# A change to a kernel

A Trainium2 kernel in raw Bass. Each change is traced through the code before it is run; then its result is given, and at the end why.

## The inputs

From the reference program:

~~~python
D_MODEL = 1024
BATCH = 1
SEQ = 256
DEPTH = 2
HEAD_DIM = 64
N_Q_HEADS = 8
N_KV_HEADS = 2
GQA_GROUP = N_Q_HEADS // N_KV_HEADS
ATTN_WIDTH = N_Q_HEADS * HEAD_DIM
KV_WIDTH = N_KV_HEADS * HEAD_DIM
QKV_COLS = ATTN_WIDTH + 2 * KV_WIDTH
CONV_WIDTH = D_MODEL - ATTN_WIDTH
IN_COLS = QKV_COLS + 3 * CONV_WIDTH
D_FF = 2752
BLOCK = 128
WINDOW = 128
N_BUCKETS = 32
MAX_DISTANCE = 128
GRID_W = 64
ROPE_THETA = 10000.0
SHORT_K = 3
HYENA_EMB = 33
HYENA_FILTER_WIDTH = 64
HYENA_MIN_DECAY = math.log(1e-2) / 0.3
HYENA_MAX_DECAY = math.log(1e-2) / 1.5
EPS = 1e-6
NEG_INF = -1e30
N_EVEN = (DEPTH + 1) // 2
N_ODD = DEPTH // 2
DEPTH_2 = 1
MEM_LEN = 256
LRU_WIDTH = 512
LRU_BLOCKS = 8
LRU_BLOCK = LRU_WIDTH // LRU_BLOCKS
CONV_WIDTH_2 = 4
LRU_C = 8.0
MLA_HEADS = 8
QK_NOPE = 64
QK_ROPE = 32
QK_HEAD = QK_NOPE + QK_ROPE
V_DIM = 64
Q_LORA = 256
KV_LORA = 128
MLA_WIDTH = MLA_HEADS * V_DIM
Q_BLOCK = 128
MIX_WIDTH = LRU_WIDTH + MLA_WIDTH
OFF_Y = LRU_WIDTH
MEM_HEADS = 4
def setup_inputs(seed=0):
    out = dict(first_inputs(seed))
    for name, value in second_inputs(seed + 1).items():
        if name != "x":
            out[name + "_2"] = value
    return out
def setup_inputs(seed=0):
    import zlib
    import numpy as np
    out = dict(_drawn_inputs(seed))
    spreads = {}
    factors = {'rel_table': 3.23,
     'norm_g': 3.282,
     'a_qk_g': 8.0,
     'a_sink': 8.0,
     'b_conv_b': 7.248,
     'c_qk_g': 8.0,
     'd_conv_b': 4.168,
     'd_f_b1': 4.389,
     'd_f_b2': 4.673,
     'd_f_b3': 3.906,
     'd_f_freq': 7.364,
     'lru_b_a_2': 64.0,
     'lru_b_i_2': 64.0,
     'q_a_norm_2': 2.679,
     'mla_q_norm_2': 3.827,
     'mla_k_norm_2': 2.885,
     'mem_attn_norm_2': 8.0,
     'mem_norm_2': 8.0,
     'mem_q_norm_2': 8.0,
     'mem_k_norm_2': 8.0,
     'ffn_conv_b_2': 64.0,
     'lru_conv_b_2': 3.65,
     'lru_out_norm_2': 4.334,
     'mla_out_norm_2': 4.944,
     'ffn_norm_2': 8.0}
    for name, (base, spread) in spreads.items():
        noise = np.random.default_rng([zlib.crc32(name.encode()), seed]).standard_normal(out[name].shape)
        drawn = base * np.exp(spread * noise) if base else spread * noise
        out[name] = __import__('jax').numpy.asarray(drawn.astype(out[name].dtype))
    for name, factor in factors.items():
        out[name] = (out[name] * factor).astype(out[name].dtype)
    return out
~~~

## The kernel

This version passes the check below. Parts that the changes do not touch are left out, as marked.

~~~python
import math
import numpy as np
import concourse.bass as bass
from concourse import mybir
ACT = mybir.ActivationFunctionType
ALU = mybir.AluOpType
AXX = mybir.AxisListType.X
F32 = mybir.dt.float32
F32R = mybir.dt.float32r
I32 = mybir.dt.int32
P = 128
S = 256
D = 1024
KD = D // P
HD = 64
NFF = 22
UNIT = 8 * P
ITEM = 3 * UNIT
MOD_COLS = ITEM // KD
# ... lines 20 to 26 stand in the diff
NPROJ = 19
EPS = 1e-6
# ... lines 29 to 34 left out
    at, out = 0, {}
# ... lines 36 to 39 left out
PARAM, N_PARAM = columns([
# ... lines 41 to 46 left out
    ("eps", 1), ("inv", 1), ("halfpi", 1)])
CONST, N_CONST = columns([
    ("ones", P), ("ident", P), ("ind2", 8 * 16), ("ind1", 8 * 16), ("indt", 8 * P), ("swap", P), ("swap96", P), ("krsel", P),
# ... lines 50 to 56 stand in the diff
    def ffn(f):
        for c in range(NFF + 1):
            names = [("w1", f, c), ("w3", f, c)] if c < NFF else []
# ... lines 60 to 70 stand in the diff
        proj(f"win{l}", 19)
        proj(f"wout{l}", 8)
        ffn(2 * l + 1)
# ... lines 74 to 80 left out
ITEMS, UNITS = stream_plan()
# ... lines 82 to 84 left out
ITEM_AT = {name: i for i, (name, _) in enumerate(ITEMS)}
# ... lines 86 to 91 left out
class Signals:
    def __init__(self, nc, known):
        self.nc, self.known, self.now, self.sems, self.found = nc, known, {}, {}, {}
    def sem(self, family):
        if family not in self.sems:
            self.sems[family] = self.nc.alloc_semaphore(family)
        return self.sems[family]
    def mark(self, family, *key, n=1):
        self.now[family] = self.now.get(family, 0) + n
        assert (family, key) not in self.found, (family, key)
        self.found[family, key] = self.now[family]
        return self.sem(family), n
    def at(self, family, *key):
        if self.known is not None:
            return self.sem(family), self.known[family, key]
        return self.sem(family), 1
def build(nc, stream, param_d, const_d, bias_d, filter_d, x_d, mem_d, pos_d, out_d, known):
    sig = Signals(nc, known)
    mark, at = sig.mark, sig.at
    def sb(name, cols, dt=F32):
        return nc.alloc_sbuf_tensor(name, [P, cols], dt)
    ring = sb("ring", RING * ITEM)
    WH = sb("WH", PARTS * UNIT, F32R)
    WL = sb("WL", PARTS * UNIT, F32R)
    par, con = sb("par", N_PARAM), sb("con", N_CONST)
# ... lines 117 to 119 left out
    XH, XL = chunks("XH", KD, F32R), chunks("XL", KD, F32R)
    SQ = chunks("SQ", KD)
    MIX = chunks("MIX", KD)
    PR = sb("PR", NPROJ * PW)[:, :].rearrange("p (c t) -> p c t", t=PW)
    pr_flat = PR.rearrange("p c t -> p (c t)")
    scr = sb("scr", 2 * ITEM)
    KF = sb("KF", 2 * 2 * 512)[:, :].rearrange("p (a f c) -> p a f c", a=2, f=2)
    knorm, cond = sb("knorm", 8), sb("cond", 8)
    acc_mod = sb("acc_mod", 2 * MOD_COLS)[:, :].rearrange("p (a n) -> p a n", a=2)
    modv = sb("modv", 144)
# ... lines 130 to 146 stand in the diff
    mix_flat = MIX.rearrange("p c t -> p (c t)")
    line = mix_flat[0:8, N_BIAS:N_BIAS + 512]
# ... lines 149 to 152 left out
    def prm(name, i=0, n=1, rows=P):
        a = PARAM[name][0] + i
        return par[0:rows, a:a + n]
# ... lines 156 to 166 left out
    def slot(name):
        i = PLACE[name] % RING
# ... lines 169 to 177 stand in the diff
        last = {}
        for u, (_, item, _) in enumerate(UNITS):
            if item == name:
                last[low_engine(u)] = (f"low_{low_engine(u)}", u)
        return list(last.values())
# ... lines 183 to 188 stand in the diff
        if name[0] == "wmo":
            return "product", "wmo", 2 * name[1] + 1
        return "product", *name
# ... lines 192 to 194 left out
    def part(which, u, k, m=P):
        return which[:, (u % PARTS) * UNIT + k * m:(u % PARTS) * UNIT + (k + 1) * m]
    def part_all(which, u):
        return which[:, (u % PARTS) * UNIT:(u % PARTS + 1) * UNIT]
    def low_of(u):
        return f"low_{low_engine(u)}", u
# ... lines 201 to 209 left out
    NORMS = {}
# ... lines 211 to 222 left out
    def normed(k, c):
        return ("normed" if "out" in NORMS[k] else "norm_low"), k, c
# ... lines 225 to 228 left out
    HEADS = {
# ... lines 230 to 252 left out
    PROJ = {name: dict(n=n, kc=KD, per=1) for name, n in
# ... lines 254 to 256 left out
    def copied(name, j):
        if name in RESID:
            return "x_added", name, j
        return ("act_copied" if j % 2 == 0 else "dve_copied"), name, j
# ... lines 261 to 263 left out
    def proj_dst(name, j):
        return V[:, :, 0:P] if name in ("win0", "win1") and j == 6 else PR[:, j, body]
# ... lines 266 to 282 left out
    def up_units(f, c):
# ... lines 284 to 305 stand in the diff
                        for w in item_read(WEIGHTS[i - RING]):
# ... lines 307 to 314 stand in the diff
                    sp.dma_start(mix_flat[0:32, 0:N_BIAS], bias_d).then_inc(*mark("bias_in", n=16))
                    sp.dma_start(posi, pos_d.partition_broadcast(P)).then_inc(*mark("pos_in", n=16))
                if name == ("ffn", 0, 12):
# ... lines 318 to 330 stand in the diff
                    sp.dma_start(memt, mem_d).then_inc(*mark("mem_in", n=16))
            for m in range(KD):
                sp.wait_ge(*at("x_added", "ffn4", m))
                sp.dma_start(out_d[:, m, :], X[:, m, :]).then_inc(*mark("out_stored", m, n=16))
            sp.wait_ge(*at("out_stored", KD - 1))
        @block.tensor
        def _(pe):
            reader = {}
            def take(b, *who):
                if b in reader:
                    pe.wait_ge(*at(*reader[b]))
# ... lines 342 to 353 stand in the diff
                    pe.wait_ge(*at("squared", k, c))
                    for t in range(2):
# ... lines 356 to 390 stand in the diff
                        pe.matmul(out(m), part(WH, u, m), GH[:, c % 2, :], start=(c == 0 and m % 2 == 0), stop=False,
                                  skip_group_check=True)
# ... lines 393 to 399 stand in the diff
                    if c < NFF:
# ... lines 401 to 407 stand in the diff
                        take(6, "line_ready")
                        pe.matmul(bank[6][0:8, :], bst("rel_table", 32), bst("onehot", 32), start=True, stop=True)\
# ... lines 410 to 417 stand in the diff
                    take(6, "net_arg", i)
                    pe.wait_ge(*(at("net_layer", i - 1) if i else at("filter_in")))
                    lhs = fst(f"w{i + 1}", rows=33 if i == 0 else 64)
                    rhs = fst("z", rows=33) if i == 0 else net[0:64, 2, :]
                    pe.matmul(bank[6][0:64, 0:S], lhs, rhs, start=True, stop=True).then_inc(*mark("net_product", i))
# ... lines 423 to 436 left out
                if 16 <= c < 20:
                    a, f = (c - 16) // 2, c % 2
                    take(6 + f, "spectrum", a, f)
                    pe.wait_ge(*at("even_odd"))
                    for t in range(2):
# ... lines 442 to 475 stand in the diff
                take(6, "head_root", k)
# ... lines 477 to 481 left out
            def head_spread(k):
                N = HEADS[k]
# ... lines 484 to 500 left out
            def attention(a, waits):
                A = ATT[a]
                n = len(A["heads"])
                def scores(h):
                    hd = A["heads"][h]
                    take(4 + h % 2, *(("scored", a, h) if A["sink"] else ("exped", a, h)))
                    if h == 0:
                        for w in waits:
# ... lines 509 to 515 left out
                for h in range(n):
# ... lines 517 to 525 left out
                    per = P // A["dv"]
# ... lines 527 to 530 left out
                    for u in range(2):
# ... lines 532 to 545 stand in the diff
                    attention("a", [("head_normed", "a", 5)])
                else:
# ... lines 548 to 565 left out
                    for c in range(4):
# ... lines 567 to 570 left out
                                             cst("ci" if a2 == 0 else "si", f * S, S), start=(i == 0), stop=(i == 3))
# ... lines 572 to 582 stand in the diff
                for g in range(2):
# ... lines 584 to 594 left out
            pe.wait_ge(*landed(("mla", 0)))
            pe.wait_ge(*at(*normed("cq", 1)))
# ... lines 597 to 601 left out
            pe.wait_ge(*at(*normed("ckv", 0)))
# ... lines 603 to 614 left out
            rope("mk")
# ... lines 616 to 624 stand in the diff
                    if what:
                        pe.wait_ge(*(at("high", u) if what == "high" else at(*low_of(u))))
                    for t in range(2):
                        if i == 0 and what == "high":
                            take(4 + t, "mv_copied", t)
                        for k in range(2):
                            kk = 2 * i + k
                            last = pe.matmul(bank[4 + t], x[:, kk, t * P:(t + 1) * P], part(which, u, k, 512),
                                             start=(kk == 0 and what == "high"), stop=(kk == 7 and what == "low"),
                                             skip_group_check=True)
# ... lines 635 to 649 stand in the diff
                    act.wait_ge(*landed(UNITS[u][1]))
                    if u >= PARTS:
# ... lines 652 to 657 stand in the diff
                    act.wait_ge(*at(*w))
                sq_read.append(("stat_sum", k) if "out" in N else ("norm_low", k, N["n"] - 1))
                for c in range(N["n"]):
                    for w in waits(c):
# ... lines 662 to 667 stand in the diff
                width = {2: 256, 1: 128, 4: 512, 8: 1024}[N["n"]]
                act.activation(small[:, 20:22], bank[6][:, 0:2], ACT.Sqrt, bias=prm("eps"), scale=1.0 / width)\
                    .then_inc(*mark("stat_root", k))
                if "out" in N:
                    return
                for c in range(N["n"]):
                    act.wait_ge(*at("scaled", k, c))
                    o = XH[:, N["at"] + c, :]
                    if N["shift"] is None:
                        ins = act.activation(o, SQ[:, c, :], ACT.Copy)
                    else:
                        ins = act.activation(o, SQ[:, c, :], ACT.Identity, bias=N["shift"][:, c:c + 1])
                    ins.then_inc(*mark("norm_high", k, c))
            def added(stage):
                return lambda c: [("x_added", stage, c)]
            def ffn(f):
                split_to(up_units(f, 0)[1])
                for c in range(NFF):
                    act.wait_ge(*at("ffn_up", f, c))
# ... lines 687 to 736 left out
            def copies(name, dst, ahead=PARTS, between=lambda j: None):
                n = PROJ[name]["n"]
                u0 = first_unit(name)
                split_to(u0)
                for j in range(n):
                    if j % 2 == 0:
                        act.wait_ge(*at("product", name, j))
                        act.activation(dst(j), src_of(name, j), ACT.Copy).then_inc(*mark("act_copied", name, j))
                    split_to(min(u0 + j + PARTS, u0 + n - 1 + ahead))
                    between(j)
# ... lines 747 to 751 left out
            def head_squares(k, waits):
                N = HEADS[k]
# ... lines 754 to 765 left out
            def attention(a):
                A = ATT[a]
# ... lines 768 to 782 left out
                for h in range(n):
# ... lines 784 to 790 left out
                    per = P // A["dv"]
# ... lines 792 to 860 left out
            for t in range(2):
                act.wait_ge(*at("mv_used", 3))
                act.activation(V[:, t, :], bank[4 + t], ACT.Copy).then_inc(*mark("mv_copied", t))
# ... lines 864 to 874 left out
        def _(pool):
            for u in range(len(UNITS)):
                if low_engine(u) == "pool":
                    pool.wait_ge(*at("high", u))
# ... lines 879 to 881 left out
        def _(dve):
            steps, cursor = [0], [0]
            def link(ins):
                steps[0] += 1
                ins.then_inc(*mark("dve_step", steps[0]))
                dve.wait_ge(*at("dve_step", steps[0]))
            def split_to(last):
                while cursor[0] <= min(last, len(UNITS) - 1):
                    u = cursor[0]
                    if low_engine(u) == "dve":
                        dve.wait_ge(*at("high", u))
# ... lines 893 to 895 left out
            def reduce_angle(x, k, *done):
                link(dve.tensor_scalar(k, x, 1.0 / (2 * math.pi), MAGIC, ALU.mult, ALU.add))
                link(dve.tensor_scalar(k, k, MAGIC, None, ALU.subtract))
                for p in TWO_PI:
# ... lines 900 to 912 stand in the diff
                def low(c):
                    dve.wait_ge(*at("norm_high", k, c))
                    xl, xh = XL[:, N["at"] + c, :], XH[:, N["at"] + c, :].bitcast(F32)
                    if N["shift"] is None:
                        ins = dve.tensor_tensor(xl, SQ[:, c, :], xh, ALU.subtract)
                    else:
                        ins = dve.scalar_tensor_tensor(xl, SQ[:, c, :], N["shift"][:, c:c + 1], xh, ALU.add, ALU.subtract)
                    ins.then_inc(*mark("norm_low", k, c))
                for c in range(n):
# ... lines 922 to 931 stand in the diff
                dve.tensor_tensor(modv[:, 3 * i:3 * i + 3], bank[7][:, 0:3], prm("b_mod", 3 * i, 3), ALU.add)\
                    .then_inc(*mark("mod_added", i))
                if i in in_done:
                    l, k = in_done[i]
                    dve.wait_ge(*at("mod_added", i))
                    dve.scalar_tensor_tensor(adav[:, 3 * l + k, 0, :], mod_cols(l, k, 1), 1.0,
                                             prm("norm_g", (3 * l + k) * 8, 8), ALU.add, ALU.mult)\
                        .then_inc(*mark("ada_in", l, k))
                if i in gate_done:
                    l, k = gate_done[i]
                    dve.wait_ge(*at("mod_added", i))
# ... lines 943 to 949 stand in the diff
                for k in range(1, KD - 1):
                    link(dve.scalar_tensor_tensor(a, w[:, k, :], cond[:, k:k + 1], a, ALU.mult, ALU.add))
                dve.scalar_tensor_tensor(a, w[:, KD - 1, :], cond[:, KD - 1:KD], a, ALU.mult, ALU.add)\
                    .then_inc(*mark("mod_acc", i))
# ... lines 954 to 959 left out
            def conv(o, src, first, taps, w, b, last=None):
                tap = lambda k: src[:, first + k:first + k + S]
                link(dve.tensor_scalar(o, tap(0), w(0), b, ALU.mult, ALU.add))
                for k in range(1, taps):
                    ins = dve.scalar_tensor_tensor(o, tap(k), w(k), o, ALU.mult, ALU.add)
                    if k < taps - 1 or last is None:
                        link(ins)
# ... lines 967 to 973 stand in the diff
                    dve.memset(small[:, 0:1], 0.0).then_inc(*mark("gu_pads"))
                for c in range(NFF):
# ... lines 976 to 993 left out
                    if c >= 2:
                        dve.wait_ge(*at("ffn_down", f, c - 2))
                    link(dve.tensor_copy(GH[:, c % 2, :], G32))
# ... lines 997 to 1005 stand in the diff
                    if f == 2:
# ... lines 1007 to 1023 stand in the diff
                    dve.wait_ge(*at("line_sum"))
# ... lines 1025 to 1052 left out
            def filter_step(c):
# ... lines 1054 to 1072 left out
                if c == 14:
                    dve.tensor_tensor(eo[:, 1], h_dec[:, 0], h_dec[:, 1], ALU.subtract).then_inc(*mark("even_odd"))
# ... lines 1075 to 1077 left out
            def copies(name, dst, ahead=PARTS, between=lambda j: None):
                n = PROJ[name]["n"]
                u0 = first_unit(name)
                split_to(u0)
                for j in range(n):
                    if j % 2 == 1:
                        dve.wait_ge(*at("product", name, j))
                        dve.tensor_copy(dst(j), src_of(name, j)).then_inc(*mark("dve_copied", name, j))
                    split_to(min(u0 + j + PARTS, u0 + n - 1 + ahead))
                    between(j)
            def resid(name, gate):
                u0, per = first_unit(name), PROJ[name]["per"]
                split_to(u0 + PARTS - 1)
                for m in range(KD):
                    dve.wait_ge(*at("product", name, m))
# ... lines 1093 to 1098 stand in the diff
                dve.wait_ge(*at("head_root", k))
                dve.reciprocal(hrstd[o:o + 16, :], hstd[o:o + 16, :]).then_inc(*mark("head_rstd", k))
# ... lines 1101 to 1114 left out
            def attention(a):
                A = ATT[a]
                n = len(A["heads"])
                per = P // A["dv"]
# ... lines 1119 to 1137 left out
                def low(c):
                    if a == "m":
                        return
                    dve.wait_ge(*at("mixed", a, c))
                    dve.tensor_tensor(XL[:, c, :], bank[c % 4][:, 0:S], XH[:, c, :].bitcast(F32), ALU.subtract)\
                        .then_inc(*mark("low_att", a, c))
                maxima(0)
                for h in range(n):
# ... lines 1146 to 1156 left out
                    if h > 0 and h % per == 0:
                        low(h // per - 1)
                low(n // per - 1)
# ... lines 1160 to 1169 stand in the diff
                if l == 0:
                    dve.wait_ge(*at("line_out"))
                    def gated_conv(j):
                        c = j - 15
                        dve.wait_ge(*at("act_copied", name, j - j % 2))
                        dve.wait_ge(*at("dve_copied", name, j - 1 + j % 2))
                        link(dve.tensor_tensor(PR[:, 11 + c, body], PR[:, 11 + c, body], PR[:, j, body], ALU.mult))
# ... lines 1177 to 1189 stand in the diff
                else:
                    def short_conv(j):
                        dve.wait_ge(*at(*copied(name, j)))
# ... lines 1193 to 1199 left out
                    for f in range(2):
                        dve.wait_ge(*at("z_spectrum", f))
                        zc, zs = bank[2 * f], bank[2 * f + 1]
                        kc, ks = KF[:, 0, f, :], KF[:, 1, f, :]
# ... lines 1204 to 1212 left out
                    for c in range(4):
                        link(dve.tensor_scalar(X1[:, c, :], X1[:, c, :], prm("skip", c), None, ALU.mult))
                        dve.wait_ge(*at("conv_sum", c))
                        dve.scalar_tensor_tensor(X1[:, c, :], bank[c][:, 0:S], knorm[:, c:c + 1], X1[:, c, :],
# ... lines 1217 to 1225 stand in the diff
                resid(f"wout{l}", adav[:, 3 * l + 1, 1, :])
                norm(("sub", l, 2))
# ... lines 1228 to 1232 left out
            def first_conv(j):
                if j < 4:
                    dve.wait_ge(*at(*copied("win2", j)))
# ... lines 1236 to 1302 left out
def put(out, table, name, value, i=0):
# ... lines 1304 to 1306 left out
def constants():
    con = np.zeros((P, N_CONST), np.float32)
# ... lines 1309 to 1362 left out
def lay_out(i):
# ... lines 1364 to 1390 left out
    con, bi, fi = constants()
# ... lines 1392 to 1406 left out
    def proj(name, w, per=3):
        a = chunked(w)
        for k in range(0, a.shape[1], per):
            blocks[name, k // per] = a[:, k:k + per]
# ... lines 1411 to 1428 left out
    blocks["mla", 0] = np.concatenate([tiled(f["w_uq_2"][0]), uk.reshape(P, -1), ukv[:, :, 64:].reshape(P, -1)], 1)
# ... lines 1430 to 1436 left out
    stream = np.zeros((len(ITEMS), P, ITEM), np.float32)
# ... lines 1438 to 1456 left out
~~~

## The check

Each version is built for the chip and then run in the instruction-level simulator with its race detector on. The run must end, and the outputs must be finite and agree with the reference within bounds. A version can fail by a data race, a semaphore race, a deadlock, NaN or inf, wrong values, a read of memory that it has not written, or a refusal by the build. The simulator fills memory that was never written with NaN and refuses most reads of bytes that still belong to an earlier tile.

## Change 1, to the kernel above

~~~diff
--- before.py
+++ after.py
@@ -20,7 +20,6 @@
 MOD_ITEMS = 9 * D // MOD_COLS
 RING = 3
 PARTS = 4
-MOD_RING = 3
 HEAD_MODS = 6
 PADL, PADR = 3, 3
 PW = S + PADL + PADR
@@ -50,7 +49,17 @@
     ("cf", 2 * S), ("sf", 2 * S), ("ci", 2 * S), ("si", 2 * S), ("cos", S), ("sin", S)])
 BIAS, N_BIAS = columns([("rel_table", 8), ("onehot", 512), ("mask", 512)])
 FILTER, N_FILTER = columns([("z", S), ("w1", 64), ("w2", 64), ("w3", 64), ("w4", 1024), ("decay", 2 * 512)])
-MODS_OF = {0: list(range(HEAD_MODS, 26)), 1: list(range(26, 48))}
+def mod_plan():
+    slot = {i: i % 4 for i in range(18)}
+    slot.update({i: i % 2 for i in range(18, 22)})
+    slot.update({i: i % 4 for i in range(22, 36)})
+    slot.update({i: 2 + i % 2 for i in range(36, 48)})
+    ffns = {}
+    for f, (a, b) in enumerate([(HEAD_MODS, 18), (22, 36), (36, 48)]):
+        n = b - a
+        ffns[f] = {(k * (NFF - 1)) // n: a + k for k in range(n)}
+    return slot, ffns, {3 * (i - 18) + 3: i for i in range(18, 22)}
+MOD_SLOT, MODS_OF, WIN_MODS = mod_plan()
 def stream_plan():
     items = [(("mod", i), ITEM) for i in range(HEAD_MODS)]
     units = []
@@ -60,11 +69,13 @@
             names += [("w2", f, c - 1)] if c > 0 else []
             items.append((("ffn", f, c), UNIT * len(names)))
             units.extend((n, ("ffn", f, c), UNIT * k) for k, n in enumerate(names))
-            if c < len(MODS_OF.get(f, [])):
+            if c in MODS_OF.get(f, {}):
                 items.append((("mod", MODS_OF[f][c]), ITEM))
     def proj(name, n):
         for k in range(0, n, 3):
             items.append(((name, k // 3), min(3, n - k) * UNIT))
+            if name == "win0" and k + 3 in WIN_MODS:
+                items.append((("mod", WIN_MODS[k + 3]), ITEM))
         units.extend(((name, j), (name, j // 3), UNIT * (j % 3)) for j in range(n))
     for l in range(2):
         ffn(2 * l)
@@ -130,17 +141,18 @@
     adav = sb("adav", 2 * 3 * 16)[:, :].rearrange("p (i k c) -> p i k c", k=2, c=8)
     SG, GH, GL = chunks("SG", 2), chunks("GH", 2, F32R), chunks("GL", 2, F32R)
     hstd, hrstd = sb("hstd", S), sb("hrstd", S)
-    pr = sb("pr", 2 * 512)[:, :].rearrange("p (a q k) -> p a q k", a=2, q=2)
-    pt = sb("pt", 2 * 512)[:, :].rearrange("p (a k q) -> p a k q", a=2, k=2)
-    V = sb("V", 2 * 512)[:, :].rearrange("p (t n) -> p t n", t=2)
-    small = sb("small", 24)
+    att = sb("att", ITEM)
+    pr = att[:, 0:1024].rearrange("p (a q k) -> p a q k", a=2, q=2)
+    pt = att[:, 1024:2048].rearrange("p (a k q) -> p a k q", a=2, k=2)
+    V = att[:, 2048:3072].rearrange("p (t n) -> p t n", t=2)
+    small = sb("small", 25)
     rates = sb("rates", 48)
     tmp = chunks("tmp", 2)
     diag, G32 = tmp[:, 0, :], tmp[:, 1, :]
     mrope = chunks("mrope", 2)
     rel_rows_d = nc.dram_tensor("rel_rows", [P, 8 * 512], F32)
     bank = [nc.alloc_psum_tensor(f"bank{b}", [P, 512], F32)[:, :] for b in range(8)]
-    mod_slots = [scr[:, 0:ITEM], scr[:, ITEM:2 * ITEM], pr_flat[:, 0:ITEM]]
+    mod_slots = [scr[:, 0:ITEM], scr[:, ITEM:2 * ITEM], pr_flat[:, 0:ITEM], att[:, :]]
     rel = scr[:, ITEM:2 * ITEM].rearrange("p (h m) -> p h m", m=384)
     sc = scr[:, 0:1024].rearrange("p (a q k) -> p a q k", a=2, q=2)
     MK = scr[:, 2048:3072].rearrange("p (c t) -> p c t", t=S)
@@ -169,9 +181,14 @@
         return ring[:, i * ITEM:i * ITEM + COLS[name]]
     def landed(name):
         if name[0] == "mod":
-            return sig.sem(f"mod_landed{name[1] % MOD_RING}"), 16 * (name[1] // MOD_RING + 1)
+            k = MOD_SLOT[name[1]]
+            return sig.sem(f"mod_landed{k}"), 16 * sum(MOD_SLOT[i] == k for i in range(name[1] + 1))
         i = PLACE[name]
         return sig.sem(f"slot_landed{i % RING}"), 16 * (i // RING + 1)
+    def on_pe(i):
+        return i < HEAD_MODS and i % 2 == 0
+    def mod_read(i):
+        return ("mod_summed" if on_pe(i) else "mod_acc"), i
     def item_read(name):
         if name[0] in ("lru", "mla"):
             return [("lru_product", 1, 1, 3) if name[0] == "lru" else ("v_product", 1)]
@@ -183,6 +200,8 @@
     def unit_used(u):
         name = UNITS[u][0]
         if name[0] in ("w1", "w3", "w2"):
+            if name[0] == "w2" and name[2] == NFF - 1:
+                return "ffn_out", name[1], KD - 1
             return {"w1": "w1_used", "w3": "ffn_up", "w2": "ffn_down"}[name[0]], *name[1:]
         if name[0] == "wmv":
             return "mv_used", name[1]
@@ -284,22 +303,25 @@
         return UNIT_AT["w1", f, c], UNIT_AT["w3", f, c]
     def scaled(k, c):
         return ("normed" if "out" in NORMS[k] else "scaled"), k, c
+    def norm_parts(key):
+        return lambda k: ("norm_high", key, k), lambda k: ("norm_low", key, k)
     def att_read(a, c):
         return ("mixed" if a == "m" else "low_att"), a, c
     with nc.Block() as block:
         @block.sync
         def _(sp):
             sp.dma_start(par[:, :], param_d).then_inc(*mark("par_in", n=16))
+            sp.dma_start(con[:, 0:2 * P], const_d[:, 0:2 * P]).then_inc(*mark("ones_in", n=16))
             for name, n in ITEMS:
                 if name[0] == "mod":
                     i = name[1]
-                    if i >= MOD_RING:
-                        sp.wait_ge(*at("mod_acc", i - MOD_RING))
+                    k = MOD_SLOT[i]
+                    for p in [p for p in range(i) if MOD_SLOT[p] == k][-1:]:
+                        sp.wait_ge(*at(*mod_read(p)))
                     if i == MODS_OF[1][0]:
                         sp.wait_ge(*at("low_att", "a", 3))
                         sp.wait_ge(*at("low_conv", 0, 3))
-                    sp.dma_start(mod_slots[i % MOD_RING], stream[ITEM_AT[name], :, 0:n])\
-                        .then_inc(sig.sem(f"mod_landed{i % MOD_RING}"), 16)
+                    sp.dma_start(mod_slots[k], stream[ITEM_AT[name], :, 0:n]).then_inc(sig.sem(f"mod_landed{k}"), 16)
                 else:
                     i = PLACE[name]
                     if i >= RING:
@@ -307,8 +329,8 @@
                             sp.wait_ge(*at(*w))
                     sp.dma_start(slot(name), stream[ITEM_AT[name], :, 0:n])\
                         .then_inc(sig.sem(f"slot_landed{i % RING}"), 16)
-                if name == ("mod", 0):
-                    sp.dma_start(con[:, :], const_d).then_inc(*mark("con_in", n=16))
+                if name == ("ffn", 0, 0):
+                    sp.dma_start(con[:, 2 * P:N_CONST], const_d[:, 2 * P:N_CONST]).then_inc(*mark("con_in", n=16))
                 if name == ("mod", 1):
                     sp.dma_start(X, x_d).then_inc(*mark("x_in", n=16))
                 if name == ("ffn", 0, 1):
@@ -318,13 +340,13 @@
                     sp.wait_ge(*at("line_ready"))
                     sp.dma_start(rel_rows_d.ap().rearrange("p (h m) -> h p m", h=8),
                                  line.unsqueeze(1).to_broadcast([8, P, 512])).then_inc(*mark("line_out", n=16))
-                if name == ("win0", 0):
-                    sp.wait_ge(*at("mod_acc", MODS_OF[0][-1]))
+                if name == ("win0", 6):
+                    sp.wait_ge(*at("mod_acc", 21))
                     sp.wait_ge(*at("line_out"))
                     skew = bass.AP(rel_rows_d, P - 1, [[8 * 512 - 1, P], [512, 8], [1, 384]])
                     sp.dma_start(rel, skew).then_inc(*mark("rel_in", n=16))
                 if name == ("ffn", 2, 1):
-                    sp.wait_ge(*at("mod_acc", 2 * MOD_ITEMS - 1))
+                    sp.wait_ge(*at("mod_acc", MODS_OF[2][0] - 1))
                     sp.dma_start(scr[:, 0:N_FILTER], filter_d).then_inc(*mark("filter_in", n=16))
                 if name == ("wout2", 0):
                     sp.wait_ge(*at("lru_out", 3))
@@ -342,12 +364,25 @@
                 reader[b] = who
             def mod_sum(i):
                 take(7, "mod_added", i)
+                if on_pe(i):
+                    w = mod_slots[MOD_SLOT[i]].rearrange("p (k n) -> p k n", k=KD)
+                    pe.wait_ge(*landed(("mod", i)))
+                    pe.wait_ge(*at("cond"))
+                    for j in range(3):
+                        for k in range(KD):
+                            last = pe.matmul(bank[7][:, j:j + 1], w[:, k, j * P:(j + 1) * P], cond[:, k:k + 1],
+                                             start=(k == 0), stop=(k == KD - 1))
+                    last.then_inc(*mark("mod_summed", i))
+                    return
                 pe.wait_ge(*at("mod_acc", i))
                 for j in range(3):
                     last = pe.matmul(bank[7][:, j:j + 1], acc_mod[:, i % 2, j * P:(j + 1) * P], ones[:, 0:1],
                                      start=True, stop=True)
                 last.then_inc(*mark("mod_summed", i))
             def norm(k):
+                norm_sum(k)
+                norm_spread(k)
+            def norm_sum(k):
                 N = NORMS[k]
                 take(6, *scaled(k, N["n"] - 1))
                 for c in range(N["n"]):
@@ -356,35 +391,62 @@
                         last = pe.matmul(bank[6][:, t:t + 1], SQ[:, c, t * P:(t + 1) * P], ones[:, 0:1],
                                          start=(c == 0 and t == 0), stop=(c == N["n"] - 1), skip_group_check=True)
                 last.then_inc(*mark("stat_sum", k))
+            def norm_spread(k):
                 pe.wait_ge(*at("diagonal", k))
                 for t in range(2):
                     last = pe.matmul(bank[6][:, S + t * P:S + (t + 1) * P], ones, diag[:, t * P:(t + 1) * P],
                                      start=True, stop=True)
                 last.then_inc(*mark("stat_spread", k))
             def ffn(f):
-                mods = MODS_OF.get(f, [])
+                mods = MODS_OF.get(f, {})
                 key = ("sub", f // 2, 2 * (f % 2)) if f < 4 else "ffn2"
                 def up(c):
                     b = bank[4 + c % 2]
                     take(4 + c % 2, *(("g32", f, c) if f < 4 else ("up_padded", c)))
+                    if c == 0:
+                        return first_up(b)
                     for a, u in enumerate(up_units(f, c)):
                         o = b[:, a * S:(a + 1) * S]
                         pe.wait_ge(*at("high", u))
                         for k in range(KD):
-                            if c == 0 and a == 0:
-                                pe.wait_ge(*at(*normed(key, k)))
                             pe.matmul(o, part(WH, u, k), XH[:, k, :], start=(k == 0), stop=False)
                             pe.matmul(o, part(WH, u, k), XL[:, k, :], start=False, stop=False)
                         pe.wait_ge(*at(*low_of(u)))
                         for k in range(KD):
                             last = pe.matmul(o, part(WL, u, k), XH[:, k, :], start=False, stop=(k == KD - 1))
                         last.then_inc(*mark("w1_used" if a == 0 else "ffn_up", f, c))
+                def first_up(b):
+                    units = list(enumerate(up_units(f, 0)))
+                    for a, u in units:
+                        o = b[:, a * S:(a + 1) * S]
+                        for which, w in ((WH, ("high", u)), (WL, low_of(u))):
+                            pe.wait_ge(*at(*w))
+                            for k in range(KD):
+                                if which is WH and a == 0:
+                                    pe.wait_ge(*at("norm_high", key, k))
+                                pe.matmul(o, part(which, u, k), XH[:, k, :], start=(which is WH and a == 0 and k == 0),
+                                          stop=False, skip_group_check=True)
+                    for a, u in units:
+                        for k in range(KD):
+                            if a == 0:
+                                pe.wait_ge(*at(*normed(key, k)))
+                            last = pe.matmul(b[:, a * S:(a + 1) * S], part(WH, u, k), XL[:, k, :], start=False,
+                                             stop=(k == KD - 1), skip_group_check=True)
+                        last.then_inc(*mark("w1_used" if a == 0 else "ffn_up", f, 0))
                 def down(c):
                     u = UNIT_AT["w2", f, c]
                     pe.wait_ge(*at("high", u))
                     pe.wait_ge(*at("gated", f, c))
                     def out(m):
                         return bank[m // 2][:, (m % 2) * S:(m % 2 + 1) * S]
+                    if c == NFF - 1:
+                        pe.wait_ge(*at(*low_of(u)))
+                        for m in range(KD):
+                            for w, x in ((WH, GH), (WH, GL), (WL, GH)):
+                                last = pe.matmul(out(m), part(w, u, m), x[:, c % 2, :], start=False, stop=(w is WL),
+                                                 skip_group_check=True)
+                            last.then_inc(*mark("ffn_out", f, m))
+                        return
                     for m in range(KD):
                         if c == 0 and m % 2 == 0:
                             take(m // 2, "x_added", f"ffn{f}", m + 1)
@@ -393,7 +455,7 @@
                         pe.matmul(out(m), part(WH, u, m), GL[:, c % 2, :], start=False, stop=False, skip_group_check=True)
                     pe.wait_ge(*at(*low_of(u)))
                     for m in range(KD):
-                        last = pe.matmul(out(m), part(WL, u, m), GH[:, c % 2, :], start=False, stop=(c == NFF - 1),
+                        last = pe.matmul(out(m), part(WL, u, m), GH[:, c % 2, :], start=False, stop=False,
                                          skip_group_check=True)
                     last.then_inc(*mark("ffn_down", f, c))
                 for c in range(NFF + 1):
@@ -401,7 +463,7 @@
                         up(c)
                     if c > 0:
                         down(c - 1)
-                    if 2 <= c < len(mods) + 2:
+                    if c - 2 in mods:
                         mod_sum(mods[c - 2])
                     if f == 0 and c == 8:
                         pe.wait_ge(*at("bias_in"))
@@ -410,8 +472,6 @@
                             .then_inc(*mark("line_sum"))
                     if f == 2:
                         filter_step(c)
-                if len(mods) == NFF:
-                    mod_sum(mods[-1])
             def filter_step(c):
                 if c in (2, 4, 6):
                     i = c // 2 - 1
@@ -442,34 +502,37 @@
                         last = pe.matmul(bank[6 + f], cst("cf" if a == 0 else "sf", t * S + f * P, P),
                                          eo[:, a, t, :], start=(t == 0), stop=(t == 1))
                     last.then_inc(*mark("spectrum_sum", a, f))
-            def proj(name, waits):
+            def proj(name, high, low, between=lambda j: None):
                 q = PROJ[name]
                 kc, per = q["kc"], q["per"]
-                for j in range(q["n"]):
+                def passes(j, parts):
                     u = UNIT_AT[name, j // per]
-                    blk = (j % per) * kc
-                    b = j % 4
-                    take(b, *copied(name, j))
+                    blk, b = (j % per) * kc, j % 4
                     tokens = name in ("win0", "win1") and j == 6
-                    halves = range(2) if tokens else (0,)
-                    def mul(w, x, t, k, start, stop):
-                        wk = part(w, u, blk + k)
-                        if tokens:
-                            return pe.matmul(bank[b][:, t * P:(t + 1) * P], x[:, k, t * P:(t + 1) * P], wk,
-                                             start=start, stop=stop, skip_group_check=True)
-                        return pe.matmul(bank[b][:, 0:S], wk, x[:, k, :], start=start, stop=stop)
-                    pe.wait_ge(*at("high", u))
-                    for t in halves:
-                        for k in range(kc):
-                            if j == 0:
-                                pe.wait_ge(*at(*waits(k)))
-                            mul(WH, XH, t, k, k == 0 and t == 0, False)
-                            mul(WH, XL, t, k, False, False)
-                    pe.wait_ge(*at(*low_of(u)))
-                    for t in halves:
-                        for k in range(kc):
-                            last = mul(WL, XH, t, k, False, k == kc - 1)
-                    last.then_inc(*mark("product", name, j))
+                    for p in parts:
+                        w, x = {"hh": (WH, XH), "hl": (WH, XL), "lh": (WL, XH)}[p]
+                        if p == "hh":
+                            take(b, *copied(name, j))
+                            pe.wait_ge(*at("high", u))
+                        if p == "lh":
+                            pe.wait_ge(*at(*low_of(u)))
+                        for t in (range(2) if tokens else (0,)):
+                            for k in range(kc):
+                                if j == 0 and p != "lh":
+                                    pe.wait_ge(*at(*(high(k) if p == "hh" else low(k))))
+                                first, wk = p == "hh" and k == 0 and t == 0, part(w, u, blk + k)
+                                lhs, rhs, o = (x[:, k, t * P:(t + 1) * P], wk, bank[b][:, t * P:(t + 1) * P]) if tokens \
+                                    else (wk, x[:, k, :], bank[b][:, 0:S])
+                                last = pe.matmul(o, lhs, rhs, start=first, stop=(p == parts[-1] and k == kc - 1),
+                                                 skip_group_check=True)
+                    return last
+                for j in range(2):
+                    passes(j, ["hh", "lh"])
+                for j in range(2):
+                    passes(j, ["hl"]).then_inc(*mark("product", name, j))
+                for j in range(2, q["n"]):
+                    passes(j, ["hh", "hl", "lh"]).then_inc(*mark("product", name, j))
+                    between(j)
             def head_sum(k):
                 N = HEADS[k]
                 r, n, o = N["rows"], len(N["src"]), N["base"]
@@ -532,14 +595,21 @@
                         last = pe.matmul(bank[b][lo:lo + A["dv"], 0:S], A["heads"][h]["v"][u], pt[:, h % 2, u, :],
                                          start=(u == 0), stop=(u == 1))
                     last.then_inc(*mark("attended", a, h))
-            pe.wait_ge(*at("con_in"))
+            pe.wait_ge(*at("ones_in"))
             for i in range(HEAD_MODS):
                 mod_sum(i)
+                if i == 1:
+                    norm_sum(("sub", 0, 0))
+                if i == 3:
+                    norm_spread(("sub", 0, 0))
+            pe.wait_ge(*at("con_in"))
             for l in range(2):
-                norm(("sub", l, 0))
+                if l == 1:
+                    norm(("sub", 1, 0))
                 ffn(2 * l)
                 norm(("sub", l, 1))
-                proj(f"win{l}", lambda k: normed(("sub", l, 1), k))
+                proj(f"win{l}", *norm_parts(("sub", l, 1)),
+                     between=lambda j: mod_sum(WIN_MODS[j - 1]) if l == 0 and j - 1 in WIN_MODS else None)
                 a = "ac"[l]
                 if l == 0:
                     head_norm("a")
@@ -572,11 +642,12 @@
                         last.then_inc(*mark("conv_sum", c))
                     rope("c")
                     attention("c", [("rotated", "c", 5)])
-                proj(f"wout{l}", lambda k: ("low_att", a, k) if k < 4 else ("low_conv", l, k - 4))
+                proj(f"wout{l}", lambda k: ("mixed", a, k) if k < 4 else ("high_conv", l, k - 4),
+                     lambda k: ("low_att", a, k) if k < 4 else ("low_conv", l, k - 4))
                 norm(("sub", l, 2))
                 ffn(2 * l + 1)
             norm("attn2")
-            proj("win2", lambda k: normed("attn2", k))
+            proj("win2", *norm_parts("attn2"))
             w = slot(("lru", 0)).rearrange("p (d g c m) -> p d g c m", d=2, g=2, c=4)
             pe.wait_ge(*landed(("lru", 0)))
             for d in range(2):
@@ -616,9 +687,9 @@
             attention("m", [("rotated", "mq", 7), ("rotated", "mk", 7), ("v_copied", 1)])
             norm("lru")
             norm("mla")
-            proj("wout2", lambda k: normed("lru", k) if k < 4 else normed("mla", k - 4))
+            proj("wout2", *[lambda k, f=f: (f, "lru", k) if k < 4 else (f, "mla", k - 4) for f in ("norm_high", "norm_low")])
             norm("mem")
-            proj("wmk", lambda k: normed("mem", k))
+            proj("wmk", *norm_parts("mem"))
             for i in range(4):
                 u = UNIT_AT["wmv", i]
                 for which, x, what in ((WH, XH, "high"), (WH, XL, None), (WL, XH, "low")):
@@ -635,15 +706,15 @@
                 last.then_inc(*mark("mv_used", i))
             head_norm("memk")
             norm("memx")
-            proj("wmq", lambda k: normed("memx", k))
+            proj("wmq", *norm_parts("memx"))
             head_norm("memq")
             attention("e", [("head_normed", "memq", 3), ("mv_copied", 1)])
-            proj("wmo", lambda k: ("low_att", "e", k))
+            proj("wmo", lambda k: ("mixed", "e", k), lambda k: ("low_att", "e", k))
             norm("ffn2")
             ffn(4)
         @block.scalar
         def _(act):
-            sq_read, cursor = [], [0]
+            sq_read, cursor = [], [0, 0]
             def split_to(last):
                 while cursor[0] <= min(last, len(UNITS) - 1):
                     u = cursor[0]
@@ -652,6 +723,10 @@
                         act.wait_ge(*at(*unit_used(u - PARTS)))
                     act.activation(part_all(WH, u), raw(u), ACT.Copy).then_inc(*mark("high", u))
                     cursor[0] += 1
+            def load_table(func):
+                act.activation(small[:, 24:25], prm("eps"), func).then_inc(*mark("table", cursor[1]))
+                act.wait_ge(*at("table", cursor[1]))
+                cursor[1] += 1
             def squares(k, waits):
                 N = NORMS[k]
                 for w in sq_read[-1:]:
@@ -662,6 +737,7 @@
                         act.wait_ge(*at(*w))
                     act.activation(SQ[:, c, :], N["src"][:, c, :], ACT.Square).then_inc(*mark("squared", k, c))
             def norm(k, waits):
+                load_table(ACT.Sqrt)
                 squares(k, waits)
                 N = NORMS[k]
                 act.wait_ge(*at("stat_sum", k))
@@ -900,13 +976,17 @@
                     link(dve.scalar_tensor_tensor(x, k, -p, x, ALU.mult, ALU.add))
                 dve.tensor_scalar(x, x, PI_IN, -PI_IN, ALU.min, ALU.max).then_inc(*mark(*done))
             def norm(k):
-                N = NORMS[k]
-                n = N["n"]
+                norm_root(k)
+                norm_parts_of(k)
+            def norm_root(k):
                 dve.wait_ge(*at("stat_root", k))
                 link(dve.reciprocal(small[:, 22:24], small[:, 20:22]))
                 for t in range(2):
                     last = dve.tensor_scalar(diag[:, t * P:(t + 1) * P], ident, small[:, 22 + t:23 + t], None, ALU.mult)
                 last.then_inc(*mark("diagonal", k))
+            def norm_parts_of(k):
+                N = NORMS[k]
+                n = N["n"]
                 dve.wait_ge(*at("stat_spread", k))
                 if k[0] == "sub":
                     dve.wait_ge(*at("ada_in", k[1], k[2]))
@@ -922,10 +1002,8 @@
                     o = N["out"][:, c, :] if "out" in N else SQ[:, c, :]
                     dve.scalar_tensor_tensor(o, N["src"][:, c, :], N["gain"][:, c:c + 1], bank[6][:, S:2 * S],
                                              ALU.mult, ALU.mult).then_inc(*mark(*scaled(k, c)))
-                    if "out" not in N and c >= 2:
-                        low(c - 2)
                 if "out" not in N:
-                    for c in range(n - 2, n):
+                    for c in range(n):
                         low(c)
             def mod_add(i):
                 dve.wait_ge(*at("mod_summed", i))
@@ -943,7 +1021,7 @@
                     dve.tensor_scalar(adav[:, 3 * l + k, 1, :], mod_cols(l, k, 2), 1.0 if k == 1 else 0.5, None, ALU.mult)\
                         .then_inc(*mark("ada_gate", l, k))
             def mod_acc(i):
-                w = mod_slots[i % MOD_RING].rearrange("p (k n) -> p k n", k=KD)
+                w = mod_slots[MOD_SLOT[i]].rearrange("p (k n) -> p k n", k=KD)
                 a = acc_mod[:, i % 2, :]
                 dve.wait_ge(*landed(("mod", i)))
                 link(dve.tensor_scalar(a, w[:, 0, :], cond[:, 0:1], None, ALU.mult))
@@ -967,7 +1045,7 @@
                     else:
                         ins.then_inc(*mark(*last))
             def ffn(f):
-                mods = MODS_OF.get(f, [])
+                mods = MODS_OF.get(f, {})
                 split_to(up_units(f, 0)[1])
                 if f == 4:
                     link(dve.memset(gu[:, :, :, :], 0.0))
@@ -997,9 +1075,9 @@
                     dve.tensor_tensor(GL[:, c % 2, :], G32, GH[:, c % 2, :].bitcast(F32), ALU.subtract)\
                         .then_inc(*mark("gated", f, c))
                     split_to(up_units(f, c)[1] + PARTS)
-                    if 2 <= c < len(mods) + 2:
+                    if c - 2 in mods:
                         mod_add(mods[c - 2])
-                    if c < len(mods):
+                    if c in mods:
                         mod_acc(mods[c])
                     if f == 0:
                         start_step(c)
@@ -1007,17 +1085,17 @@
                         filter_step(c)
                     if c > 0:
                         split_to(UNIT_AT["w2", f, c - 1] + PARTS)
-                for c in range(NFF, len(mods) + 2):
-                    mod_add(mods[c - 2])
-                if mods:
+                if NFF - 2 in mods:
+                    mod_add(mods[NFF - 2])
+                if f in (0, 2):
                     link(dve.memset(PR[:, :, 0:PADL], 0.0))
                     link(dve.memset(PR[:, :, PADL + S:PW], 0.0))
                 gate = None
                 if f < 4:
                     dve.wait_ge(*at("ada_gate", f // 2, 2 * (f % 2)))
                     gate = adav[:, 3 * (f // 2) + 2 * (f % 2), 1, :]
-                dve.wait_ge(*at("ffn_down", f, NFF - 1))
                 for m in range(KD):
+                    dve.wait_ge(*at("ffn_out", f, m))
                     add_x(f"ffn{f}", m, bank[m // 2][:, (m % 2) * S:(m % 2 + 1) * S], gate)
             def start_step(c):
                 if c == 9:
@@ -1093,6 +1171,11 @@
                     add_x(name, m, bank[m % 4][:, 0:S], gate)
                     if m < KD - 1 and m % per == per - 1:
                         split_to(u0 + m // per + PARTS)
+            def split_conv(l, c):
+                dve.tensor_copy(XH[:, 4 + c, :], MIX[:, 4 + c, :]).then_inc(*mark("high_conv", l, c))
+                dve.wait_ge(*at("high_conv", l, c))
+                dve.tensor_tensor(XL[:, 4 + c, :], MIX[:, 4 + c, :], XH[:, 4 + c, :].bitcast(F32), ALU.subtract)\
+                    .then_inc(*mark("low_conv", l, c))
             def head_norm(k):
                 N = HEADS[k]
                 o = N["base"]
@@ -1160,10 +1243,16 @@
             dve.wait_ge(*at("par_in"))
             dve.wait_ge(*at("cond"))
             for i in range(HEAD_MODS):
-                mod_acc(i)
+                if not on_pe(i):
+                    mod_acc(i)
+                if i == 3:
+                    norm_root(("sub", 0, 0))
                 mod_add(i)
             for l in range(2):
-                norm(("sub", l, 0))
+                if l == 0:
+                    norm_parts_of(("sub", 0, 0))
+                else:
+                    norm(("sub", 1, 0))
                 ffn(2 * l)
                 norm(("sub", l, 1))
                 name = f"win{l}"
@@ -1177,13 +1266,18 @@
                         o = MIX[:, 4 + c, :]
                         conv(o, PR[:, 11 + c, :], PADL - 1, 3, lambda k: prm("bconv_w", 4 * k + c), prm("bconv_b", c))
                         link(dve.tensor_tensor(o, o, PR[:, 7 + c, body], ALU.mult))
-                    copies(name, lambda j: proj_dst(name, j), between=lambda j: gated_conv(j - 1) if j >= 16 else None)
+                    def between(j):
+                        if j in WIN_MODS:
+                            mod_acc(WIN_MODS[j])
+                        if j - 2 in WIN_MODS:
+                            mod_add(WIN_MODS[j - 2])
+                        if j >= 16:
+                            gated_conv(j - 1)
+                    copies(name, lambda j: proj_dst(name, j), between=between)
                     gated_conv(18)
                     dve.wait_ge(*at("product", name, 18))
                     for c in range(4):
-                        link(dve.tensor_copy(XH[:, 4 + c, :], MIX[:, 4 + c, :]))
-                        dve.tensor_tensor(XL[:, 4 + c, :], MIX[:, 4 + c, :], XH[:, 4 + c, :].bitcast(F32), ALU.subtract)\
-                            .then_inc(*mark("low_conv", 0, c))
+                        split_conv(0, c)
                     head_norm("a")
                     dve.wait_ge(*at("rel_in"))
                     attention("a")
@@ -1217,9 +1311,7 @@
                                                  ALU.mult, ALU.add).then_inc(*mark("convolved", c))
                         dve.wait_ge(*at("convolved", c))
                         link(dve.tensor_tensor(MIX[:, 4 + c, :], MIX[:, 4 + c, :], X1[:, c, :], ALU.mult))
-                        link(dve.tensor_copy(XH[:, 4 + c, :], MIX[:, 4 + c, :]))
-                        dve.tensor_tensor(XL[:, 4 + c, :], MIX[:, 4 + c, :], XH[:, 4 + c, :].bitcast(F32), ALU.subtract)\
-                            .then_inc(*mark("low_conv", 1, c))
+                        split_conv(1, c)
                     rope("c")
                     attention("c")
                 dve.wait_ge(*at("ada_gate", l, 1))
~~~

### Trace

1. Hunks in order.
- `MOD_RING` goes; `mod_plan()` gives `MOD_SLOT` (four slots), `MODS_OF` dicts and `WIN_MODS`.
- `stream_plan`: the placing of mod items in the ffn and `win0` streams.
- Buffers: `pr`, `pt`, `V` become views of `att`, which is also mod slot 3; `small` gains column 24.
- `landed`, `on_pe`, `mod_read`, and `unit_used` for the last `w2`.
- SP: `ones_in` and `con_in` split the constants; mod waits, `rel` and filter waits are renumbered.
- PE: direct mod sums in bank 7, split norm, `first_up` (bank 4), last `down` with `ffn_out` (banks 0-3), new `proj` passes, early first norm.
- ACT: `load_table`.
- DVE: split norm, lows after all scales, mod schedule, PR pads, per-m `ffn_out` waits, `split_conv`, `win0` mods.

2. Mod schedule. f=0: `k*21//12` gives keys 0,1,3,5,7,8,10,12,14,15,17,19 for mods 6..17. f=1: 0,1,3,4,...,18,19 for mods 22..35. f=2 repeats the first keys for 36..47. `WIN_MODS` is {3:18, 6:19, 9:20, 12:21}. Are `acc_mod` halves overwritten early? Equal parity lies at least three values of c apart, and `mod_add` at c+2 waits for `mod_summed`. In the head, mods 1, 3, 5 share half 1, but `mod_add(1)` and `mod_add(2)` precede `mod_acc(3)`. This closes. The last add is at c=21, within both loops.

3. Are the modulation values in time? Each mod holds three chunks. Layer 0 sub 1 needs its scale through mod 13 and gate through 15, both in ffn 0. Sub 2 needs its scale through mod 21, finished in `win0`; its gate ends at 23 in ffn 1. Layer 1 sub 0 ends at 31, in ffn 1. Sub 1 ends its gate at 39, in ffn 2. Closed.

4. Slots. Mod 4 waits for `mod_summed` 0, mod 5 for `mod_acc` 1, mod 8 for `mod_summed` 4. Mods 18..21 alternate between the two halves of `scr`; 18 waits for 16, 19 for 17, 20 for 18, 21 for 19. The `rel` load waits for `mod_acc` 21. `landed` counts each slot's predecessors, so mod 18 is the sixth on slot 0 (0,4,8,12,16,18), value 96. The preceding DMA on each slot has been consumed before the next is issued, so increments do not mix.

5. `att` as slot 3: does a mod overwrite V or `pt` in use? ACT writes V at `win0` j=6 after a product that follows PE's sum of mod 15. Mod 23 is issued after SP's wait on `low_att`, "a", 3, hence after the last attended product. Mod 37 waits for mod 35. Filter data sits in `scr`, and mods 36..47 use slots 2 and 3. The placing of `net` and `eo`, and DVE's reads of bank 7 in `filter_step`, are in lines left out and decide nothing here. Pads: PR is zeroed at the end of ffn 0 and ffn 2, after the last slot-2 mod, before `win0` and `win1`.

6. Head. PE waits for `ones_in`, sums mods 0 and 1, then runs `norm_sum`; DVE waits for `stat_root` after `mod_acc(3)`; PE runs `norm_spread` after mod sum 3. No cycle: DVE's `mod_add(3)` follows `diagonal`, and PE reaches mod sum 3 needing only `mod_acc(3)` and `mod_added` 2. `ident` is covered by `ones_in` through `stat_sum` and `stat_root`. In the direct sum each column opens with `start=(k == 0)` and ends before the next opens, so clearing bank 7's bits hurts no open group.

7. `first_up`: only a=0, k=0 has start. The Trainium skill's page on PSUM says `first_mm` clears the whole 2 KiB bank in the written quadrants, so a=1's first matmul finds clear bits in columns 256:512 and overwrites. Closed. XL reads wait for `normed`, and `low_of` units do not depend on XL.

8. `proj`: j=0 and 1 run hh and lh in banks 0 and 1, then hl without start. `stop=True` before hl changes nothing, as that page states for `last_mm`. In `wout`, XH waits for `mixed` or `high_conv`, both marked by their writers. At j=4 PE runs `mod_sum(18)` after DVE's `mod_acc` at j=3; the add follows at j=5. No cycle.

9. `load_table` writes `small[:, 24:25]`, read nowhere, each write waited for before the next. The column exists, since `small` has 25.

10. Last `down`, c=21. `out(m)` is `bank[m // 2][:, (m % 2) * S:(m % 2 + 1) * S]`: m=0 is bank 0 columns 0:256, m=1 is bank 0 columns 256:512, m=2 starts bank 1. PE now finishes m and marks it:
`last.then_inc(*mark("ffn_out", f, m))`
It then goes straight to m=1 with three matmuls into bank 0. DVE runs
`dve.wait_ge(*at("ffn_out", f, m))`
and `add_x(f"ffn{f}", m, bank[m // 2]...)`.
With m=0 it waits for value 1 of `ffn_out` and reads bank 0.

11. Does anything hold PE's m=1 writes back until that read ends? In the `c == NFF - 1` branch the only waits are `high`, `gated` and `low_of`, all before the m loop. `take(m // 2, ...)` belongs to c=0. So the PE writes of m=1 and the DVE read of m=0 are unordered, in the same bank and all four quadrants.

12. Do disjoint columns save it? They do not: the Trainium skill's PSUM page gives the collision by bank × 32-partition quadrant, disjoint columns included, raised as `PSUM_COLLISION`. The old code waited for `ffn_down`, f, 21, marked after every m, so all bank writes had ended. That wait was removed. The same pair occurs for (2,3), (4,5), (6,7) and in each of the five ffns.

13. Timing: three 256-column matmuls of m=1 follow at once. DVE wakes on the increment of m=0 and its read of 256 columns begins while they run, unless DVE is late. DVE has only split, mod, memset and gate work behind it after `gated` 21, the same signal that releases PE. It may arrive late for m=0, yet no semaphore orders the pair, so an order-based detector sees it on every schedule.

14. Other uses of the renamed signal: GH reuse waits on `ffn_down` c-2, at most 19, still marked. The last `w2` unit maps to `ffn_out`, 7. Closed.

15. Weighing: the slots, dependencies, start flags and pads that could be traced hold. The one fault is the half-bank release at the end of the first ffn: PE writes bank 0 for m=1 with DVE reading bank 0 for m=0. It is certain as a missing order and first met in ffn 0. The forecast is a PSUM bank conflict reported as a data race; a pass remains possible only if same-bank, different-column accesses go unchecked.

Verdict before the run: it fails with a data race (chance of passing: 17 in 100).

### Result

The version failed with a data race.

~~~text
PsumBankConflict: PSUM bank conflict (core 0): DVE READ(bank0) and the earlier PE WRITE(bank0) both use PSUM bank 0, partitions 0-31, and nothing orders them: the earlier instruction is PE instruction #1702 and engine DVE is only synchronized with PE instructions through #1699.
Prior Instruction I-2555 :  PE Matmult out=[dt.float32@bank0_set+256:[[512, 128], [1, 256]]] in=[dt.float32r@GH_set+256:[[512, 128], [1, 256]], dt.float32r@WL_set+1152:[[4096, 128], [1, 128]]] start_tensor_calc=False stop_tensor_calc=True tile_size=(128, 128) tile_position=(0, 0)  update:S[ffn_out]++1
Current Instruction I-16982 : DVE TensorScalarPtr wait:S[ffn_out]>=1 out=[dt.float32@X_set:[[2048, 128], [1, 256]]] in=[dt.float32@bank0_set:[[512, 128], [1, 256]], dt.float32@adav_set+8:[[96, 128], [1, 1]], dt.float32@X_set:[[2048, 128], [1, 256]]] op0=AluOpType.mult reverse0=False op1=AluOpType.add reverse1=False apply_transpose=False is_tensor_scalar_addr=False is_scalar_tensor_tensor=True is_tensor_tensor_scan=False negate_second_output=False  update:S[x_added]++1
~~~

## Trying a fix

Steps 10 to 12 found this fault. PE #1702, which writes `bank0_set+256`, is m=1's last matmul; DVE's `ffn_out` >= 1 covers PE only through #1699, m=0's last. A repair must hold each even m's read until its odd partner's writes end; odd m's wait already does.

~~~diff
--- before.py
+++ after.py
@@ -1096,5 +1096,5 @@
                     gate = adav[:, 3 * (f // 2) + 2 * (f % 2), 1, :]
                 for m in range(KD):
-                    dve.wait_ge(*at("ffn_out", f, m))
+                    dve.wait_ge(*at("ffn_out", f, m | 1))
                     add_x(f"ffn{f}", m, bank[m // 2][:, (m % 2) * S:(m % 2 + 1) * S], gate)
             def start_step(c):
~~~

`m | 1` gives 1, 1, 3, 3, 5, 5, 7, 7, so both halves of a bank are written before DVE reads either, in all five ffns. The index stays below `KD`, every mark exists, and PE waits for no `x_added` inside the last `down`, so no cycle arises. The remaining risk is a hidden fault, chiefly mods 36 to 47 beside the filter work, whose placing of `net` and `eo` is left out. A pass is more likely than not. Chance of passing: 77 in 100.

The patched version passed the check.

The pass confirms that the pair is ordered and that the whole change, with the patch, passes the check; no hunk was tested alone, and the patched version was not run on a chip. The patch cures the fault and gives up overlap only within a bank. "A repair must hold each even m's read" is too strong: a PE wait on even m's `x_added` before odd m's writes would order them too. The filter risk rested on left-out lines.

## Why change 1 failed

The rule is the checker's and the Trainium skill's PSUM page's: accesses by two engines to one bank × quadrant need an order, whichever columns they touch. Before the change, `ffn_down`, f, `NFF - 1` came after all eight m and protected the reads. By that page, a chip on which the two accesses overlap raises `PSUM_COLLISION`, and the reader gets mostly wrong data.

The trace in hindsight. Steps 10 to 12 decided it: the `ffn_out` wait for m=0, no PE wait before m=1, and the rule by bank and quadrant. They hold. Step 5 left some placing to unprinted lines, and the pass of the patched version showed no fault there. The result settles the doubt in step 15: same-bank, different-column accesses are checked.

To carry over. When a wait for a whole PSUM result is split into one wait per piece, check every TensorE write to the same bank and quadrants, not merely the write to the columns read: each must come before the awaited increment or must itself wait for the read to end.
